# A change to a kernel

A Trainium2 kernel in raw Bass. Each change is traced through the code before it is run; then its result is given, and at the end why.

## The inputs

From the reference program:

~~~python
D_MODEL = 1024
BATCH = 1
SEQ = 2048
DEPTH = 1
DEC_BATCH = 1
DEC_SEQ = 64
PAST_LEN = 512
CHUNK = 64
EPS = 1e-6
NEG_INF = -1e30
A_HEADS = 8
A_KV_HEADS = 2
A_HEAD_DIM = 64
A_GROUP = A_HEADS // A_KV_HEADS
A_WIDTH = A_HEADS * A_HEAD_DIM
A_KV_WIDTH = A_KV_HEADS * A_HEAD_DIM
WINDOW = 128
WIN_CHUNKS = WINDOW // CHUNK
ROPE_DIM = A_HEAD_DIM // 4
ROPE_THETA = 500000.0
ATTN_SCALE = A_HEAD_DIM ** -0.5
B_HEADS = 4
B_KEY_DIM = 128
B_VAL_DIM = 128
B_KEY_WIDTH = B_HEADS * B_KEY_DIM
B_WIDTH = B_HEADS * B_VAL_DIM
COL_SIZES = (A_WIDTH, A_KV_WIDTH, A_KV_WIDTH, A_WIDTH,
             B_KEY_WIDTH, B_KEY_WIDTH, B_WIDTH, B_WIDTH,
             D_MODEL, D_MODEL)
W_IN_COLS = (A_WIDTH + 2 * A_KV_WIDTH + A_WIDTH + 2 * B_KEY_WIDTH
             + 2 * B_WIDTH + 2 * D_MODEL)
kernel_name = 'hybrid_swa_sink_hgrn2_gated_merge_stream_step'
_drawn_inputs = setup_inputs
def setup_inputs(seed: int = 0) -> dict:
    key = jax.random.key(seed)
    ks = jax.random.split(key, 16)
    f32 = jnp.float32
    nrm = jax.random.normal
    return {
        'x_prompt': nrm(ks[0], (BATCH, SEQ, D_MODEL), f32),
        'x_sample': nrm(ks[1], (DEC_BATCH, DEC_SEQ, D_MODEL), f32),
        'cache_attn_k': nrm(ks[2], (DEPTH, DEC_BATCH, WINDOW, A_KV_HEADS, A_HEAD_DIM), f32),
        'cache_attn_v': nrm(ks[3], (DEPTH, DEC_BATCH, WINDOW, A_KV_HEADS, A_HEAD_DIM), f32),
        'state_hgrn': 0.5 * nrm(ks[4], (DEPTH, DEC_BATCH, B_HEADS, B_KEY_DIM, B_VAL_DIM), f32),
        'norm_gain': 1.0 + 0.01 * nrm(ks[5], (DEPTH, D_MODEL), f32),
        'w_in': nrm(ks[6], (DEPTH, D_MODEL, W_IN_COLS), f32) * D_MODEL ** -0.5,
        'attn_sinks': 0.5 * nrm(ks[7], (DEPTH, A_HEADS), f32),
        'hgrn_lb_logits': 0.1 * nrm(ks[8], (DEPTH + 1, B_KEY_WIDTH), f32),
        'hgrn_norm_gain': 1.0 + 0.01 * nrm(ks[9], (DEPTH, B_WIDTH), f32),
        'w_branch_a': nrm(ks[10], (DEPTH, A_WIDTH, D_MODEL), f32) * A_WIDTH ** -0.5,
        'w_branch_b': nrm(ks[11], (DEPTH, B_WIDTH, D_MODEL), f32) * B_WIDTH ** -0.5,
        'w_out': nrm(ks[12], (DEPTH, D_MODEL, D_MODEL), f32) * D_MODEL ** -0.5,
        'final_norm_gain': 1.0 + 0.01 * nrm(ks[13], (D_MODEL,), f32),
    }
def setup_inputs(seed=0):
    import zlib
    import numpy as np
    out = dict(_drawn_inputs(seed))
    spreads = {}
    factors = {'norm_gain': 5.022, 'attn_sinks': 8.0, 'hgrn_norm_gain': 8.0, 'final_norm_gain': 5.483}
    for name, (base, spread) in spreads.items():
        noise = np.random.default_rng([zlib.crc32(name.encode()), seed]).standard_normal(out[name].shape)
        drawn = base * np.exp(spread * noise) if base else spread * noise
        out[name] = __import__('jax').numpy.asarray(drawn.astype(out[name].dtype))
    for name, factor in factors.items():
        out[name] = (out[name] * factor).astype(out[name].dtype)
    return out
~~~

## The kernel

This version passes the check below. Parts that the changes do not touch are left out, as marked.

~~~python
from collections import deque
from contextlib import ExitStack
import concourse.mybir as mybir
F32 = mybir.dt.float32
F32R = mybir.dt.float32r
BF16 = mybir.dt.bfloat16
I32 = mybir.dt.int32
ACT = mybir.ActivationFunctionType
ALU = mybir.AluOpType
AX = mybir.AxisListType
P = 128
D_MODEL = 1024
SEQ, DEC_SEQ = 2048, 64
CHUNK = 64
EPS = 1e-6
NEG_INF = -1e30
WINDOW = 128
HEAD_DIM = 64
A_KV = 2
A_GROUP = 4
ATTN_SCALE = HEAD_DIM ** -0.5
ROPE_DIM = HEAD_DIM // 4
ROPE_THETA = 500000.0
PAST_LEN = 512
B_HEADS = 4
CHUNKS = (SEQ + DEC_SEQ) // CHUNK
GROUPS = 3
NCH = CHUNKS // GROUPS
T = NCH * CHUNK
SUBS = [(0, 5), (5, NCH)]
HALF = max(b - a for a, b in SUBS) * CHUNK
KT = D_MODEL // P
TILES = [(i * P, min(P, T - i * P)) for i in range((T + P - 1) // P)]
NT = len(TILES)
MERGES = D_MODEL // P
START = 16
HT = T // 2
FIRST_PAIRS = 1
GATES = [f"{n}{j}" for n in ("ma", "mb") for j in range(MERGES)]
PLAIN = (["ak", "av", "bf0"] + [f"aq{j}" for j in range(A_GROUP)]
         + [f"{n}{h}" for h in range(B_HEADS) for n in ("bf", "bq", "bi", "bg")][1:]
         + [f"ag{j}" for j in range(A_GROUP)] + GATES[:2 * FIRST_PAIRS])
MIXED = GATES[2 * FIRST_PAIRS:]
BLOCKS = (PLAIN + MIXED + [f"wab{j}" for j in range(MERGES)]
          + [f"wo{hf}{kp}" for hf in range(2) for kp in range(KT // 2)])
NB, NP = len(BLOCKS), len(PLAIN)
BLOCK = {n: b for b, n in enumerate(BLOCKS)}
FIRST = 3
PAIRS = len(MIXED) // 2
OPS = []
for pair in range(PAIRS):
    OPS += [("a11", pair)] + [("s4", pair - 1)] * (pair > 0)
    OPS += [(n, pair) for n in ("a12", "s3", "a22", "s2", "s1")]
OPS.append(("s4", PAIRS - 1))
NO = len(OPS)
OP = {o: n for n, o in enumerate(OPS)}
OP_BANK = {"a11": 0, "a12": 0, "a22": 1, "s3": 2, "s2": 3, "s1": 4, "s4": 4}
AHEAD = 5
HALVES = 8
NAMES = ([(b, i) for b in range(NP) for i in range(2)] + [(o, 0) for o in OPS]
         + [(b, i) for b in range(NP + len(MIXED), NB) for i in range(2)])
UNITS = len(NAMES)
PART = {n: u for u, n in enumerate(NAMES)}
def ring():
    order, held = deque(range(HALVES)), {}
    loads, place, older, nth = [0] * HALVES, {}, {}, {}
    for g in range(GROUPS):
        for name in NAMES:
            if g == 0 and name == (OPS[0], 0):
                raw = [order.popleft() for _ in range(2)]
                below = [held[h] for h in raw]
            if g == 0 and name == (BLOCK["wab0"], 0):
                order.extendleft(reversed(raw))
                held[raw[0]], held[raw[1]] = "raw_1", "raw_2"
            h = order.popleft()
            order.append(h)
            u = g, *name
            place[u], older[u], held[h] = h, held.get(h), u
            if g or name[0] not in OP:
                loads[h] += 1
                nth[u] = loads[h]
    return place, older, nth, raw, below
PLACE, OLDER, NTH, RAW, BELOW_RAW = ring()
KEPT = {}
for n in NAMES:
    KEPT[0, *n] = 1 + sum(PLACE[u] == PLACE[0, *n] for u in KEPT)
X_STEPS = [("x_square", 0, 0), ("x_sum", 0, 0), ("x_square", 1, 0), ("x_split", 0, 0),
           ("x_sum", 1, 0), ("x_split", 1, 0)]
OUT_BANKS = [3, 4, 5, 0, 1, 2]
def steps(g):
    last, out = g == GROUPS - 1, []
    def block(n):
        return [(kind, n, s) for s in range(2) for kind in ("proj", "evac")]
    hgrn = [["kend_t0", "kend_t1"], ["v_t0", "v_t1"], ["scores_b0", "scores_b1"], ["update0"],
            [], ["read_out0", "read_out1"], [], ["sum_sq0", "sum_sq1"]]
    def recurrence(n, h):
        return [(k[:-1], h, int(k[-1])) for k in hgrn[n]] if h >= 0 else []
    out += [(kind, n, s) for s in range(2) for n in ("ak", "av", "bf0") for kind in ("proj", "evac")]
    for n in ["aq0", "aq1"]:
        out += block(n)
    out += [("v_win", r, 0) for r in range(3)] + [("k_win", 0, 0)]
    for n in ["aq2", "aq3"]:
        out += block(n)
    heads = [(f"{n}{h}", s) for h in range(B_HEADS) for n in ("bf", "bq", "bi", "bg") for s in range(2)]
    for n, half in list(enumerate(heads))[2:]:
        h, i, k = n // 8, n % 8, (n - 2) // 2
        out.append(("proj", *half))
        chunk = [("attend", k - 2, 0)] if n % 2 else [("probs_t", k - 2, 0), ("scores", k, 0)]
        parts = [[t for t in chunk if 0 <= t[1] < NCH], [("evac", *half)], recurrence(i, h - 1)]
        order = {0: (2, 0, 1), 3: (0, 1, 2)}.get(i, (0, 2, 1))
        out += [t for j in order for t in parts[j]]
        if n % 2 == 0:
            out += [(kind, c, 0) for kind, c in (("softmax", k), ("normalise", k - 1)) if 0 <= c < NCH]
        if i == 4:
            out.append(("keys", h, 0))
        if i == 0 and h >= 2:
            out.append(("finish", h - 2, 0))
    gates = [(f"ag{j}", s) for j in range(A_GROUP) for s in range(2)]
    for n, half in enumerate(gates):
        parts = [("evac", *half)], recurrence(n, B_HEADS - 1)
        out += [("proj", *half)] + (parts[1] + parts[0] if n == 1 else parts[0] + parts[1])
        if n == 4:
            out.append(("finish", B_HEADS - 2, 0))
    out.append(("t_mix", 0, 0))
    def prep(*ops):
        return [("prep", n, 0) for n in ops if g == 0 and n < NO]
    firsts = PLAIN[NP - 2 * FIRST_PAIRS:]
    for n, half in enumerate((m, s) for m in firsts for s in range(2)):
        out += [("proj", *half), ("evac", *half)]
        out += {2 * len(firsts) - 4: prep(0, 1), 2 * len(firsts) - 2: prep(2, 3)}.get(n, [])
        out += {1: [("t_high", 0, 0)], 2: [("t_high", 1, 0), ("t_high", 2, 0)]}.get(n, [])
    out += [("t_last", 0, 0)] + prep(4) + [("finish", B_HEADS - 1, 0)]
    for n in range(NO):
        out += prep(n + AHEAD) + [("prod", n, 0)]
        out += {NO - 3: [("fetch", 0, 0)], NO - 1: [("fetch", 1, 0), ("refill", 0, 0)]}.get(n, [])
    for j in range(MERGES):
        out += [(n, j, s) for n in ("ya", "yb") for s in range(2)]
    for p in range(KT):
        if not last:
            out += {0: X_STEPS[:1], 1: X_STEPS[1:2], 2: X_STEPS[2:4], 4: X_STEPS[4:]}.get(p, [])
        out.append(("out", p // 4, p % 4))
    return out
def banks(step):
    kind, a, b = step
    return {"v_win": [7 - a], "k_win": [4], "scores": [3, 4], "probs_t": [5], "attend": [6],
            "kend_t": [7 - b], "v_t": [7 - b], "scores_b": [7 - 2 * b], "update": [3, 4, 5, 6, 7],
            "read_out": [7 - b], "sum_sq": [7 - 2 * b], "x_sum": [6 + a]}.get(kind, [])
def plan(g, count):
    count, use, proj = list(count), {}, 0
    place = {}
    for s in steps(g):
        if s[0] in ("proj", "ya", "yb"):
            bs, proj = [proj % 3], proj + 1
        elif s[0] == "prod":
            bs = [OP_BANK[OPS[s[1]][0]]]
        elif s[0] == "out":
            bs = OUT_BANKS if s[2] == 0 else []
        else:
            bs = banks(s) if s[0] != "evac" else []
        place[s] = bs
        for b in bs:
            use[s, b] = count[b]
            count[b] += 1
    return use, place, count
PLAN = []
for group in range(GROUPS):
    PLAN.append(plan(group, PLAN[-1][2] if PLAN else [int(b in (6, 7)) for b in range(8)]))
UPDATE_BANKS = {5: [0, 2], 3: [4, 6], 4: [1, 3, 5, 7], 7: [8, 10], 6: [9]}
UPDATE_BANK = {c: b for b, cs in UPDATE_BANKS.items() for c in cs}
def program(nc, x, x_t, w, cache_k, cache_v, state, norm_gain, sinks, lb_logits, hgrn_gain, final_gain,
            rope_cos, rope_sin, causal, identity, first_mask, keep_state,
            y, win_k, win_v, state_first, state_last):
    ctx = ExitStack()
    base = (nc.sbuf_base + 31) // 32 * 32
    top = [base]
    def sb(name, shape, dt=F32, at=None):
        size = 2 if dt == BF16 else 4
        for n in shape[1:]:
            size *= n
        size = (size + 31) // 32 * 32
        if at is None:
            at = top[0]
            top[0] += size
        return nc.alloc_sbuf_tensor_at(name, shape, dt, offset=at), at, at + size
    def own(name, shape, dt=F32, at=None):
        return sb(name, shape, dt, at)[0]
    x_hi = own("x_hi", [P, KT, T], F32R)
    x_lo, at_x_lo, _ = sb("x_lo", [P, KT, T], F32R)
    x_raw = own("x_raw", [P, KT, T], F32, at_x_lo)
    ga_hi, at_ga_hi, _ = sb("ga_hi", [P, NCH, A_GROUP, CHUNK], F32R)
    gb_hi, at_gb_hi, _ = sb("gb_hi", [P, B_HEADS, T], F32R)
    ga_lo, at_ga_lo, _ = sb("ga_lo", [P, NCH, A_GROUP, CHUNK], F32R)
    gb_lo, at_gb_lo, _ = sb("gb_lo", [P, B_HEADS, T], F32R)
    q_rot = own("q_rot", [P, NCH, A_GROUP, CHUNK], F32, at_ga_hi)
    attn_o = own("attn_o", [P, NCH, A_GROUP, CHUNK], F32, at_ga_lo)
    q_dec = own("q_dec", [P, B_HEADS, T], F32, at_gb_hi)
    gate_b = own("gate_b", [P, B_HEADS, T], F32, at_gb_lo)
    res = own("res", [P, NT, D_MODEL], F32, at_ga_hi)
    w_unit, w_raw, w_at = [], [], []
    for h in range(HALVES):
        t, at, end = sb(f"w_unit{h}", [P, 2, KT // 2, P], F32R)
        w_unit.append(t)
        w_at.append(at)
        w_raw.append(own(f"w_raw{h}", [P, KT // 2, P], F32, (at + end) // 2))
    raw_1, raw_2 = [own(f"raw_{i + 1}", [P, KT, P], F32, w_at[RAW[i]]) for i in range(2)]
    parts = nc.dram_tensor("w_parts", (UNITS, P, 2, KT // 2, P), F32).ap()
# ... lines 207 to 226 left out
    f, at_f, _ = sb("f", [P, T + 1])
    prod = own("prod", [P, T])
    sq, at_sq, _ = sb("sq", [P, T])
    sq_lo = own("sq_lo", [P, T], F32R, at_sq)
    sq_hi, rs, ob = own("sq_hi", [P, T], F32R), own("rs", [P, T]), own("ob", [P, T])
    t_one = own("t_one", [P, 4, HT], F32, at_f)
    merged_bytes = 2 * MERGES * T * 4
    assert top[0] - region <= merged_bytes, (top[0] - region, merged_bytes)
# ... lines 235 to 255 left out
    top[0] = attn_at
    t_hi, at_t_hi, _ = sb("t_hi", [P, 3, 4, HT], F32R)
    t_lo, at_t_lo, _ = sb("t_lo", [P, 3, 4, HT], F32R)
    t_top = own("t_top", [P, 3, 4, HT], F32, at_t_hi)
    t_sum = own("t_sum", [P, 3, 4, HT], F32, at_t_lo)
    assert top[0] >= tables_end
    u_sum, at_u, _ = sb("u_sum", [P, 2, HT])
    v_sum = own("v_sum", [P, HT])
    raw = own("raw", [P, T], F32, at_u)
    scratch = own("scratch", [P, D_MODEL], F32, at_u)
    assert top[0] <= nc.sbuf_usable_end, (top[0], nc.sbuf_usable_end)
    pb = [nc.alloc_psum_tensor(f"bank{b}", [P, 512], F32) for b in range(8)]
    full = [nc.alloc_semaphore(f"bank{b}_full") for b in range(8)]
    read = [nc.alloc_semaphore(f"bank{b}_read") for b in range(8)]
    sem = nc.alloc_semaphore
    w_landed = [sem(f"w_landed{h}") for h in range(HALVES)]
    w_kept = [sem(f"w_kept{h}") for h in range(HALVES)]
    w_high, w_split = sem("w_high"), sem("w_split")
    piece_used = sem("piece_used")
    consts_in, consts_made = sem("consts_in"), sem("consts_made")
# ... lines 276 to 283 left out
    raw_in = [sem(f"raw_in{q}") for q in range(4)]
    s_made = sem("s_made")
    t_back, t_made, t_high, t_split, t_one_low = (sem("t_back"), sem("t_made"), sem("t_high"), sem("t_split"),
                                                  sem("t_one_low"))
    fgain_in = sem("fgain_in")
    sq_high, sq_split = sem("sq_high"), sem("sq_split")
# ... lines 290 to 302 left out
    def use(g, last, step, b):
        if g is None:
            return 0
        return PLAN[g][0][step, b]
    def wait_full(eng, g, last, step, b):
        eng.wait_ge(full[b], use(g, last, step, b) + 1)
    def wait_read(eng, g, last, step, b):
        eng.wait_ge(read[b], START + use(g, last, step, b) + 1)
    def wait_block_read(eng, g, last, name):
        halves = [("proj", name, s) for s in range(2)]
        if bank_of(g, halves[0]) != bank_of(g, halves[1]):
            wait_read(eng, g, last, halves[0], bank_of(g, halves[0]))
        wait_read(eng, g, last, halves[1], bank_of(g, halves[1]))
    def wait_bank_free(eng, g, last, step, b):
        eng.wait_ge(read[b], START + use(g, last, step, b))
    def bank_of(g, step):
        return PLAN[g][1][step][0]
    def sub(s):
        return SUBS[s][0] * CHUNK, SUBS[s][1] * CHUNK
    def wait_used(eng, u):
        g, name, i = u
        last = g == GROUPS - 1
        if name in OP:
            step = ("prod", OP[name], 0)
        elif BLOCKS[name].startswith("wo"):
            eng.wait_ge(piece_used, 8 * g + 4 * int(BLOCKS[name][2]) + int(BLOCKS[name][3]) + 1)
            return
        elif BLOCKS[name].startswith("wab"):
            step = ("ya" if i == 0 else "yb", int(BLOCKS[name][3:]), 1)
        else:
            step = ("proj", BLOCKS[name], 1)
        wait_full(eng, g, last, step, bank_of(g, step))
    def wait_kept(eng, u):
        if u[0] == 0:
            eng.wait_ge(w_kept[PLACE[u]], 16 * KEPT[u])
    def wait_op_done(eng, g, last, n):
        step = ("prod", n, 0)
        wait_full(eng, g, last, step, bank_of(g, step))
    def wait_ring(eng, n):
        u = OLDER[0, OPS[n], 0]
        wait_used(eng, u)
        wait_kept(eng, u)
    def high_of(u):
        return w_unit[PLACE[u]][:, 0]
    def low_of(u):
        return w_unit[PLACE[u]][:, 1]
    def op_source(n):
        return {"a11": raw_1[:, 0:4, :], "a12": raw_1[:, 4:8, :], "a22": raw_2[:, 4:8, :], "s1": raw_2[:, 0:4, :],
                "s4": raw_1[:, 4:8, :]}.get(OPS[n][0], w_raw[PLACE[0, OPS[n], 0]][:])
    def split_count(n):
        return PART[OPS[n], 0] + 1
    def groups(eng, body):
        for g in range(GROUPS):
            body(g, g == GROUPS - 1)
    def first_square(s, q):
        n = sub(s)[1] - sub(s)[0]
        tile, i = [[(x_sq, 0), (x_sq, 1), (x_acc, 1), (x_acc, 0)], [(x_sq, 0), (x_sq, 1), (x_acc, 1), (x_sq, 0)]][s][q]
        return tile[:, i, :, 0:n]
    def add_squares(eng, s, gn):
        n = sub(s)[1] - sub(s)[0]
        v = x_acc[:, s, :, 0:n]
        for q in range(1, 4):
            eng.wait_ge(x_squared[s], 4 * gn + q + 1)
            eng.tensor_tensor(v, v, x_sq[:, (3 * s + q - 1) % 2, :, 0:n], ALU.add).then_inc(x_added[s], 1)
            eng.wait_ge(x_added[s], 3 * gn + q)
        eng.tensor_tensor(v[:, 0], v[:, 0], v[:, 1], ALU.add).then_inc(x_summed[s], 1)
    block = ctx.enter_context(nc.Block())
    @block.sync
    def _(sp):
        def free(v):
            wait_used(sp, v)
            wait_kept(sp, v)
        def load_unit(g, name, i):
            u = g, name, i
            v, h = OLDER[u], PLACE[u]
            if v in ("raw_1", "raw_2"):
                n = OP["s4" if v == "raw_1" else "s1", PAIRS - 1]
                sp.wait_ge(w_split, split_count(n))
            elif v:
                free(v)
            if g:
                sp.dma_start(w_unit[h][:].bitcast(F32), parts[PART[name, i]]).then_inc(w_landed[h], 16)
            else:
                sp.dma_start(w_raw[h][:], w[name, :, 4 * i:4 * i + 4, :]).then_inc(w_landed[h], 16)
        def load_block(g, b):
            for i in range(2):
                load_unit(g, b, i)
        def load_pair(p):
            b = NP + 2 * p
            if p == 0:
                free(BELOW_RAW[0])
                free(BELOW_RAW[1])
            else:
                sp.wait_ge(s_made, 4 * p)
            sp.dma_start(raw_1[:, 0:4, :], w[b, :, 0:4, :]).then_inc(raw_in[0], 16)
            if p:
                sp.wait_ge(w_split, split_count(OP["a22", p - 1]))
            sp.dma_start(raw_2[:, 4:8, :], w[b + 1, :, 4:8, :]).then_inc(raw_in[3], 16)
            if p:
                sp.wait_ge(w_split, split_count(OP["s1", p - 1]))
            sp.dma_start(raw_2[:, 0:4, :], w[b + 1, :, 0:4, :]).then_inc(raw_in[2], 16)
            if p:
                sp.wait_ge(w_split, split_count(OP["s4", p - 1]))
            sp.dma_start(raw_1[:, 4:8, :], w[b, :, 4:8, :]).then_inc(raw_in[1], 16)
        def load_tables(g):
            sp.dma_start(cos[:], rope_cos[g]).then_inc(rope_in, 16)
            sp.dma_start(sin[:], rope_sin[g]).then_inc(rope_in, 16)
        def fetch_x(g, s):
            lo, hi = sub(s)
            for q in range(4):
                k = slice(2 * q, 2 * q + 2)
                sp.dma_start(x_raw[:, k, lo:hi], x_t[g, :, k, lo:hi]).then_inc(x_landed[s][q], 16)
        fetch_x(0, 0)
        sp.dma_start(gain[:], norm_gain).then_inc(gain_in, 16)
        load_block(0, 0)
        fetch_x(0, 1)
        load_block(0, 1)
        load_block(0, 2)
        for t, a in ((carry_k, cache_k), (carry_v, cache_v), (ident, identity), (caus, causal),
                     (gain_b, hgrn_gain), (sink, sinks), (carry_s, state)):
            sp.dma_start(t[:], a).then_inc(consts_in, 16)
        load_block(0, 3)
        load_tables(0)
        def body(g, last):
            sp.wait_ge(row_max, START + NCH * g)
            sp.dma_start(amask[:], first_mask[g]).then_inc(flags_in, 16)
            sp.wait_ge(last_made, START + B_HEADS * g)
            sp.dma_start(keep[:], keep_state[g]).then_inc(flags_in, 16)
            for b in range(HALVES // 2, NP):
                load_block(g, b)
            if g == 0:
                for p in range(PAIRS):
                    load_pair(p)
            else:
                for o in OPS:
                    load_unit(g, o, 0)
            for j in range(MERGES):
                load_block(g, BLOCK[f"wab{j}"])
                if j == 3:
                    sp.dma_start(fgain[:], final_gain).then_inc(fgain_in, 16)
                    if not last:
                        fetch_x(g + 1, 0)
                        fetch_x(g + 1, 1)
                        load_tables(g + 1)
            for i in range(KT):
                load_block(g, BLOCK[f"wo{i // 4}{i % 4}"])
                if i == 3:
                    s = ("yb", MERGES - 1, 1)
                    wait_full(sp, g, last, s, bank_of(g, s))
                    for i, (t0, n) in enumerate(TILES):
                        sp.dma_start(res[0:n, i, :], x[g, t0:t0 + n, :]).then_inc(res_in[i], 16)
            if not last:
                for b in range(HALVES // 2):
                    load_block(g + 1, b)
            for i, (t0, n) in enumerate(TILES):
                sp.wait_ge(y_made, NT * g + i + 1)
                sp.dma_start(y[g, t0:t0 + n, :], res[0:n, i, :]).then_inc(y_out, 16)
        groups(sp, body)
        sp.wait_ge(y_out, START + 16 * NT * GROUPS)
        sp.wait_ge(windows_out, 16 * 4 * GROUPS)
        sp.wait_ge(first_out, START + 16 * B_HEADS * GROUPS)
        sp.wait_ge(last_out, START + 16 * B_HEADS * GROUPS)
    @block.gpsimd
    def _(pool):
# ... lines 467 to 469 left out
        def low(name, i):
            u = 0, name, i
            pool.wait_ge(w_high, PART[name, i] + 1)
            source = op_source(OP[name]) if name in OP else w_raw[PLACE[u]][:]
            pool.tensor_tensor(low_of(u), source, high_of(u).bitcast(F32), ALU.subtract).then_inc(w_split, 1)
        def x_back(dst, k, t):
            v = slice(4 * k, 4 * k + 4), slice(HT * t, HT * t + HT)
            pool.tensor_tensor(dst, x_hi[:, v[0], v[1]].bitcast(F32), x_lo[:, v[0], v[1]].bitcast(F32),
                               ALU.add).then_inc(t_back, 1)
        def body(g, last):
            for u, name in enumerate(NAMES):
                if g == 0 and u >= 2 * FIRST:
                    low(*name)
                if name == (BLOCK["ag0"], 1):
                    wait_read(pool, g, last, ("attend", NCH - 1, 0), 6)
                    pool.wait_ge(windows_out, 16 * 4 * (g + 1))
                    pool.wait_ge(f_used, START + B_HEADS * (g + 1))
                    x_back(t_sum[:, 2], 1, 1)
                    x_back(t_top[:, 0], 0, 1)
                if name == (BLOCK["wo03"], 1) and not last:
                    add_squares(pool, 1, g + 1)
# ... lines 491 to 499 left out
    def _(act):
        links = [0]
        def link(ins):
            links[0] += 1
            ins.then_inc(act_step, 1)
            act.wait_ge(act_step, links[0])
        kept = [0]
        def keep_to(part):
            while kept[0] <= part:
                u = 0, *NAMES[kept[0]]
                act.wait_ge(w_split, kept[0] + 1)
                act.dma_start(parts[kept[0]], w_unit[PLACE[u]][:].bitcast(F32)).then_inc(w_kept[PLACE[u]], 16)
                kept[0] += 1
        def high(b):
            for i in range(2):
                u = 0, b, i
                act.wait_ge(w_landed[PLACE[u]], 16 * NTH[u])
                act.activation(high_of(u), w_raw[PLACE[u]][:], ACT.Copy).then_inc(w_high, 1)
        def op_high(n):
            op, p = OPS[n]
            wait_ring(act, n)
            if op in ("a11", "a12", "a22"):
                act.wait_ge(raw_in[{"a11": 0, "a12": 1, "a22": 3}[op]], 16 * (p + 1))
            else:
                act.wait_ge(s_made, 4 * p + (1 if op == "s3" else 4))
            act.activation(high_of((0, OPS[n], 0)), op_source(n), ACT.Copy).then_inc(w_high, 1)
            keep_to(PART[OPS[n], 0] - 2)
        def prepare_x(step, g, gn, last):
            kind, s, _ = step
# ... lines 529 to 554 left out
            else:
                for q in range(4):
                    k = slice(2 * q, 2 * q + 2)
                    act.wait_ge(x_scaled, 8 * gn + 4 * s + q + 1)
                    act.activation(x_hi[:, k, lo:hi], x_raw[:, k, lo:hi], ACT.Copy).then_inc(x_high, 1)
        act.dma_start(logit[:], lb_logits).then_inc(logit_in, 16)
        act.wait_ge(lb_max, 1)
# ... lines 562 to 571 left out
        def body(g, last):
            act.sem_clear(act_step)
            links[0] = 0
            def ahead(n):
                b = BLOCK[n] + 2
                if g == 0 and FIRST <= b < NB and (b < NP or BLOCK[n] >= NP):
                    high(b)
                    keep_to(PART[b, 0] - 2)
                elif g == 0 and b >= NB:
                    keep_to(PART[BLOCK[n] + 1, 1] if BLOCK[n] + 1 < NB else UNITS - 1)
            for step in steps(g):
# ... lines 583 to 633 left out
                elif kind == "v_win":
                    cs = range(4 * a, min(4 * a + 4, NCH))
                    b = banks(step)[0]
                    wait_full(act, g, last, step, b)
                    act.activation(v_win[:, cs[0]:cs[-1] + 1, :], pb[b][:, 0:P * len(cs)].rearrange(
                        "p (c d) -> p c d", d=P), ACT.Copy).then_inc(read[b], 1)
                elif kind == "k_win":
# ... lines 641 to 698 left out
                elif kind == "sum_sq":
# ... lines 700 to 702 left out
                    act.activation(rs[:, lo:hi], pb[b][:, 0:hi - lo], ACT.Sqrt, scale=1.0 / P,
                                   bias=eps[:]).then_inc(read[b], 1)
                elif kind == "t_high":
                    act.wait_ge(t_made, 4 * g + (4 if a else 2))
                    act.activation(t_hi[:, a], t_sum[:, a], ACT.Copy).then_inc(t_high, 1)
                elif kind == "t_last":
                    done = ("proj", PLAIN[-1], 1)
                    wait_full(act, g, last, done, bank_of(g, done))
                    act.activation(x_hi[:, 0:4, HT:T], t_one[:], ACT.Copy).then_inc(t_high, 1)
                elif kind == "prep":
                    op_high(a)
                elif kind == "fetch":
                    if g == 0:
                        high(BLOCK[f"wab{a}"])
                elif kind == "prod":
                    op, p = OPS[a]
                    bank = bank_of(g, step)
                    q = p + FIRST_PAIRS
                    br, j = q // 4, 2 * (q % 4)
                    if op == "a11":
                        wait_full(act, g, last, step, bank)
                        if q == 4:
                            act.wait_ge(finished, START + B_HEADS * (g + 1))
                        act.activation(u_sum[:, p % 2, :], pb[bank][:, 0:HT], ACT.Copy).then_inc(read[bank], 1)
                    elif op == "a12":
                        wait_full(act, g, last, step, bank)
                        act.activation(sig[:, br, j, 0:HT], pb[bank][:, 0:HT], ACT.Sigmoid).then_inc(read[bank], 1)
                    elif op in ("s2", "s1", "s4"):
                        mixed = ("prod", OP["a22", p], 0) if op == "s2" else step
                        wait_read(act, g, last, mixed, bank_of(g, mixed))
                        v = sig[:, br, j, HT:T] if op == "s4" else sig[:, br, j + 1, (HT if op == "s1" else 0):][:, 0:HT]
                        act.activation(v, v, ACT.Sigmoid).then_inc(gates_made, 1)
                elif kind == "ya" and s == 0:
# ... lines 736 to 750 left out
    def _(dve):
        links = [0]
        def link(ins):
            links[0] += 1
            ins.then_inc(dve_step, 1)
            dve.wait_ge(dve_step, links[0])
        def prepare_x(step, g, gn, last):
# ... lines 758 to 766 left out
            elif kind == "x_split":
# ... lines 768 to 770 left out
                def x_low(q):
                    k = slice(2 * q, 2 * q + 2)
                    dve.wait_ge(x_high, 8 * gn + 4 * s + q + 1)
                    dve.tensor_tensor(x_lo[:, k, lo:hi], x_raw[:, k, lo:hi], x_hi[:, k, lo:hi].bitcast(F32),
                                      ALU.subtract).then_inc(x_split, 1)
                for q in range(4):
                    for kt in (2 * q, 2 * q + 1):
# ... lines 778 to 793 left out
        dve.tensor_tensor(logit[:], logit[:], lb[:, None, :].broadcast_to([P, 2, 4]),
                          ALU.subtract).then_inc(lb_max, 1)
        dve.wait_ge(lb_exp, 1)
        link(dve.tensor_tensor(lb[:], logit[:, 0, :], logit[:, 1, :], ALU.add))
# ... lines 798 to 805 left out
        def split(hi, lo, val):
            link(dve.tensor_copy(hi, val))
            return dve.tensor_tensor(lo, val, hi.bitcast(F32), ALU.subtract)
        def final_norm(g, i):
            n = TILES[i][1]
            dve.wait_ge(fgain_in, 16 * (g + 1))
            dve.wait_ge(y_root, NT * g + i + 1)
            link(dve.reciprocal(yss[0:n, i:i + 1], yss[0:n, i:i + 1]))
            dve.scalar_tensor_tensor(out=res[0:n, i, :], in0=res[0:n, i, :], scalar=yss[0:n, i:i + 1],
                                     in1=fgain[0:n, :], op0=ALU.mult, op1=ALU.mult).then_inc(y_made, 1)
        def rotate(dst, first):
            v = "p (c t) -> p c t"
            link(dve.tensor_tensor(dst, raw[:].rearrange(v, t=CHUNK), cos[:].rearrange(v, t=CHUNK), ALU.mult))
            link(dve.stream_shuffle(swap[:], raw[:], [i ^ (ROPE_DIM // 2) for i in range(32)]))
            dve.tensor_tensor(swap[:], swap[:], sin[:], ALU.mult).then_inc(raw_free, 1)
            dve.wait_ge(raw_free, START + first)
            return dve.tensor_tensor(dst, dst, swap[:].rearrange(v, t=CHUNK), ALU.add)
        def body(g, last):
            dve.sem_clear(dve_step)
            links[0] = 0
            for step in steps(g):
                kind, a, s = step
                if kind == "evac":
# ... lines 829 to 852 left out
                    elif n == "bf" and s == 1:
# ... lines 854 to 859 left out
                        link(dve.memset(f[:, 0:T + 1:CHUNK], 0.0))
                        link(dve.tensor_tensor_scan(prod[:], f[:, 0:T], start_f[:], 0.0, ALU.mult, ALU.add))
                        link(dve.tensor_copy(decay[:, h, :], prod[:, CHUNK - 1:T:CHUNK]))
                    elif n == "bq":
                        h = int(a[2:])
                        wait_full(dve, g, last, step, bank)
                        dve.tensor_tensor(q_dec[:, h, lo:hi], src, prod[:, lo:hi], ALU.mult).then_inc(read[bank], 1)
                    elif n == "bg":
                        h = int(a[2:])
# ... lines 869 to 883 left out
                elif kind == "keys":
# ... lines 885 to 888 left out
                    dve.tensor_tensor_scan(rev[:, ::-1], f[:, T:0:-1], end_one[:, ::-1],
                                           0.0, ALU.mult, ALU.add).then_inc(f_used, 1)
                    link(dve.reciprocal(inv[:], prod[:]))
                    dve.wait_ge(f_used, START + B_HEADS * g + h + 1)
                    link(dve.tensor_tensor(inv[:], inv[:], keyb[:], ALU.mult))
# ... lines 894 to 926 left out
                    if h and s == 0:
                        wait_full(dve, g, last, ("read_out", h - 1, 1), 6)
                    wait_full(dve, g, last, step, b)
                    link(dve.memset(pad[:], 0.0))
                    if s == 0:
                        dve.copy_predicated(sc_t[:, 0:4, :], caus[:, None, :].broadcast_to([P, 4, P]),
                                            pb[b][:].rearrange("p (i t) -> p i t", i=4)).then_inc(read[b], 1)
                    else:
                        dve.copy_predicated(sc_t[:, 4, :], caus[:], pb[b][:, 0:P])
                        dve.copy_predicated(sc_t[0:CHUNK, 5, 0:CHUNK], caus[0:CHUNK, 0:CHUNK],
                                            pb[b][0:CHUNK, P:P + CHUNK]).then_inc(read[b], 1)
                elif kind == "update":
                    h = a
                    if h:
                        wait_full(dve, g, last, ("read_out", h - 1, 1), 6)
                    dve.wait_ge(first_out, START + 16 * (B_HEADS * g + h))
                    dve.wait_ge(last_out, START + 16 * (B_HEADS * g + h))
                    link(dve.tensor_copy(st[:, 0, :], carry_s[:, h, :]))
                    for c in range(NCH):
                        b = UPDATE_BANK[c]
                        i = UPDATE_BANKS[b].index(c)
                        if i == 0:
                            wait_full(dve, g, last, step, b)
                        dst = carry_s[:, h, :] if c == NCH - 1 else s_first[:] if c == 0 else st[:, c + 1, :]
                        ins = dve.scalar_tensor_tensor(
                            out=dst, in0=st[:, c, :], scalar=decay[:, h, c:c + 1],
                            in1=pb[b][:, i * P:(i + 1) * P], op0=ALU.mult, op1=ALU.add)
                        if c == 0:
                            ins.then_inc(first_made, 1)
                            dve.wait_ge(first_made, B_HEADS * g + h + 1)
                            dve.wait_ge(flags_in, 32 * (g + 1))
                            link(dve.memset(st[:, 1, :], 0.0))
                            link(dve.copy_predicated(st[:, 1, :], keep[:].broadcast_to([P, P]), s_first[:]))
                        elif c == NCH - 1:
                            ins.then_inc(last_made, 1)
                            dve.wait_ge(last_made, START + B_HEADS * g + h + 1)
                            dve.sem_inc(read[b], 1)
                        elif c == UPDATE_BANKS[b][-1]:
                            ins.then_inc(read[b], 1)
                            wait_read(dve, g, last, step, b)
                        else:
                            link(ins)
                elif kind == "read_out" and s == 1:
                    dve.wait_ge(sq_high, B_HEADS * g + a + 1)
                    dve.tensor_tensor(sq_lo[:], sq[:], sq_hi[:].bitcast(F32), ALU.subtract).then_inc(sq_split, 1)
                elif kind == "finish":
                    h = a
                    wait_read(dve, g, last, ("sum_sq", h, 0), 7)
                    wait_read(dve, g, last, ("sum_sq", h, 1), 5)
                    dve.wait_ge(ob_copied, 2 * (B_HEADS * g + h + 1))
                    wait_block_read(dve, g, last, f"bg{h}")
                    link(dve.reciprocal(rs[:], rs[:]))
                    link(dve.scalar_tensor_tensor(out=ob[:], in0=ob[:], scalar=gain_b[:, h:h + 1], in1=rs[:],
                                                  op0=ALU.mult, op1=ALU.mult))
                    link(dve.tensor_tensor(ob[:], ob[:], gate_b[:, h, :], ALU.mult))
                    split(gb_hi[:, h, :], gb_lo[:, h, :], ob[:]).then_inc(finished, 1)
                elif kind == "t_mix":
                    def back(dst, k, t):
                        v = slice(4 * k, 4 * k + 4), slice(HT * t, HT * t + HT)
                        return dve.tensor_tensor(dst, x_hi[:, v[0], v[1]].bitcast(F32),
                                                 x_lo[:, v[0], v[1]].bitcast(F32), ALU.add)
                    dve.wait_ge(t_back, 2 * g + 2)
                    back(t_sum[:, 1], 1, 0)
                    link(back(t_top[:, 1], 0, 0))
                    dve.tensor_tensor(t_one[:], t_top[:, 0], t_top[:, 1], ALU.subtract).then_inc(t_made, 1)
                    dve.tensor_tensor(t_sum[:, 0], t_sum[:, 2], t_top[:, 0], ALU.subtract).then_inc(t_made, 1)
                    dve.wait_ge(t_made, 4 * g + 2)
                    dve.tensor_tensor(t_sum[:, 2], t_sum[:, 2], t_one[:], ALU.subtract).then_inc(t_made, 1)
                    dve.wait_ge(t_made, 4 * g + 3)
                    dve.tensor_tensor(t_sum[:, 1], t_sum[:, 1], t_sum[:, 2], ALU.subtract).then_inc(t_made, 1)
                elif kind == "t_high":
                    dve.wait_ge(t_high, 4 * g + a + 1)
                    dve.tensor_tensor(t_lo[:, a], t_sum[:, a], t_hi[:, a].bitcast(F32),
                                      ALU.subtract).then_inc(t_split, 1)
                elif kind == "t_last":
                    dve.wait_ge(t_high, 4 * g + 4)
                    dve.tensor_tensor(x_lo[:, 0:4, HT:T], t_one[:], x_hi[:, 0:4, HT:T].bitcast(F32),
                                      ALU.subtract).then_inc(t_one_low, 1)
                elif kind == "prep" and OPS[a][0] == "s3":
                    n, p = a, OPS[a][1]
                    wait_ring(dve, n)
                    dve.wait_ge(raw_in[0], 16 * (p + 1))
                    dve.wait_ge(raw_in[2], 16 * (p + 1))
                    dve.tensor_tensor(w_raw[PLACE[0, OPS[n], 0]][:], raw_1[:, 0:4, :], raw_2[:, 0:4, :],
                                      ALU.subtract).then_inc(s_made, 1)
                elif kind == "prep" and OPS[a][0] == "s2":
                    n, p = a, OPS[a][1]
                    s_two = w_raw[PLACE[0, OPS[n], 0]][:]
                    dve.wait_ge(raw_in[3], 16 * (p + 1))
                    dve.wait_ge(s_made, 4 * p + 1)
                    dve.tensor_tensor(raw_2[:, 0:4, :], raw_2[:, 0:4, :], raw_2[:, 4:8, :], ALU.add).then_inc(s_made, 1)
                    wait_ring(dve, n)
                    dve.wait_ge(s_made, 4 * p + 2)
                    dve.tensor_tensor(s_two, raw_2[:, 0:4, :], raw_1[:, 0:4, :], ALU.subtract).then_inc(s_made, 1)
                    dve.wait_ge(s_made, 4 * p + 3)
                    dve.wait_ge(w_split, split_count(OP["a12", p]))
                    dve.tensor_tensor(raw_1[:, 4:8, :], raw_1[:, 4:8, :], s_two, ALU.subtract).then_inc(s_made, 1)
                elif kind == "prod" and OPS[a][0] in ("s2", "s1", "s4"):
                    op, p = OPS[a]
                    q = p + FIRST_PAIRS
                    br, j = q // 4, 2 * (q % 4)
                    u = u_sum[:, p % 2, :]
                    def take(dst, add, of):
                        at = ("prod", OP[of, p], 0)
                        b = bank_of(g, at)
                        wait_full(dve, g, last, at, b)
                        dve.tensor_tensor(dst, add, pb[b][:, 0:HT], ALU.add).then_inc(read[b], 1)
                        if of in ("s2", "s3"):
                            wait_read(dve, g, last, at, b)
                    if op == "s2":
                        wait_read(dve, g, last, ("prod", OP["a11", p], 0), 0)
                        take(u, u, "s2")
                        take(v_sum[:], u, "s3")
                        take(sig[:, br, j + 1, 0:HT], v_sum[:], "a22")
                    elif op == "s1":
                        take(sig[:, br, j + 1, HT:T], v_sum[:], "s1")
                    else:
                        take(sig[:, br, j, HT:T], u, "s4")
                elif kind == "refill" and not last:
                    wait_op_done(dve, g, last, NO - 1)
                    dve.memset(start_f[:], 0.0)
                    link(dve.memset(end_one[:], 0.0))
                    link(dve.memset(end_one[:, CHUNK - 1:T:CHUNK], 1.0))
                elif kind == "ya":
                    bank = bank_of(g, step)
                    lo, hi = sub(s)
                    v = sig[:, 0, a, lo:hi]
                    wait_full(dve, g, last, step, bank)
                    if a % 2 == 0 and s == 0:
                        n = sum(o[0] in ("s2", "s1", "s4") for o in OPS[:OP["s4", 4 + a // 2 - FIRST_PAIRS] + 1])
                        dve.wait_ge(gates_made, 3 * PAIRS * g + n)
                    dve.tensor_tensor(v, v, pb[bank][:, 0:hi - lo], ALU.mult).then_inc(read[bank], 1)
                elif kind == "yb":
                    bank = bank_of(g, step)
                    lo, hi = sub(s)
                    va, vv = sig[:, 0, a, lo:hi], sig[:, 1, a, lo:hi]
                    wait_full(dve, g, last, step, bank)
                    dve.tensor_tensor(vv, vv, pb[bank][:, 0:hi - lo], ALU.mult).then_inc(read[bank], 1)
                    wait_read(dve, g, last, step, bank)
                    wait_read(dve, g, last, ("ya", a, s), bank_of(g, ("ya", a, s)))
                    link(dve.tensor_tensor(va, va, vv, ALU.add))
                    split(m_hi[:, a, lo:hi], m_lo[:, a, lo:hi], va).then_inc(merged, 1)
                elif kind == "out" and s == 3:
                    for i, (t0, n) in enumerate(TILES):
                        b = OUT_BANKS[i]
                        r = res[0:n, i, 512 * a:512 * a + 512]
                        wait_full(dve, g, last, ("out", a, 0), b)
                        dve.wait_ge(res_in[i], 16 * (g + 1))
# ... lines 1075 to 1087 left out
    def _(pe):
        def three_pass(out, w_h, w_l, m_h, m_l, first, last_of_bank, **more):
            pe.matmul(out, w_h, m_h, start=first, stop=False, **more)
            pe.matmul(out, w_h, m_l, start=False, stop=False, **more)
            return pe.matmul(out, w_l, m_h, start=False, stop=last_of_bank, **more)
        def x_side(op, k):
            old = {"a11": (0, 0), "a12": (4, 0), "s1": (0, HT), "s4": (4, HT)}
            if op in old:
                k0, t0 = old[op]
                return [t[:, k0 + k, t0:t0 + HT] for t in (x_hi, x_lo)]
            q = {"s3": 0, "a22": 1, "s2": 2}[op]
            return [t[:, q, k, :] for t in (t_hi, t_lo)]
        def wait_unit(u):
            if u in KEPT:
                pe.wait_ge(w_split, PART[u[1:]] + 1)
            else:
                pe.wait_ge(w_landed[PLACE[u]], 16 * NTH[u])
# ... lines 1105 to 1127 left out
        def body(g, last):
            for step in steps(g):
                kind, a, s = step
                if kind == "proj":
# ... lines 1132 to 1135 left out
                    for k in range(KT):
# ... lines 1137 to 1141 left out
                        ins = three_pass(pb[bank][:, 0:hi - lo], high_of(u)[:, k % 4, :], low_of(u)[:, k % 4, :],
                                         x_hi[:, k, lo:hi], x_lo[:, k, lo:hi], k == 0, k == KT - 1)
                    ins.then_inc(full[bank], 1)
                elif kind == "prod":
                    op, p = OPS[a]
                    bank = bank_of(g, step)
                    u = g, OPS[a], 0
                    wait_unit(u)
                    if p == 0 and op in ("s3", "a22", "s2"):
                        pe.wait_ge(t_split, 3 * g + {"s3": 1, "a22": 2, "s2": 3}[op])
                    if p == 0 and op == "s1":
                        pe.wait_ge(t_one_low, g + 1)
                    wait_bank_free(pe, g, last, step, bank)
                    for k in range(4):
                        ins = three_pass(pb[bank][:, 0:HT], high_of(u)[:, k, :], low_of(u)[:, k, :],
                                         *x_side(op, k), k == 0 and op not in ("a12", "s4"), k == 3,
                                         skip_group_check=True)
# ... lines 1159 to 1313 left out
def rope_tables():
    import numpy as np
    half = ROPE_DIM // 2
    inv = np.power(np.float32(ROPE_THETA), -np.arange(half, dtype=np.float32) * np.float32(2.0 / ROPE_DIM))
    pos = np.concatenate([PAST_LEN + np.arange(DEC_SEQ), np.arange(SEQ)]).astype(np.float32)
    ang = (inv.astype(np.float32)[:, None] * pos[None, :]).astype(np.float32).astype(np.float64)
    cos = np.ones((HEAD_DIM, pos.size), np.float32)
    sin = np.zeros((HEAD_DIM, pos.size), np.float32)
    cos[:half], cos[half:ROPE_DIM] = np.cos(ang), np.cos(ang)
    sin[:half], sin[half:ROPE_DIM] = -np.sin(ang), np.sin(ang)
    return [np.ascontiguousarray(np.tile(t, (A_KV, 1)).reshape(P, GROUPS, T).transpose(1, 0, 2))
            for t in (cos, sin)]
# ... lines 1326 to 1328 left out
    def heads(rows):
        return rows.reshape(A_KV, A_GROUP, HEAD_DIM, -1).transpose(1, 0, 2, 3).reshape(A_GROUP, P, -1)
    def tiled(cols):
        return cols.reshape(KT, P, P).transpose(1, 0, 2)
# ... lines 1333 to 1379 left out
OUTPUTS = {
# ... lines 1381 to 1383 left out
def kernel(**inputs):
# ... lines 1385 to 1389 left out
    args = {n: nc.dram_tensor(f"in_{n}", a.shape, mybir.dt.from_np(a.dtype), kind="ExternalInput").ap()
            for n, a in arrays.items()}
    outs = {n: nc.dram_tensor(f"out_{n}", shape, F32, kind="ExternalOutput").ap() for n, shape in OUTPUTS.items()}
# ... lines 1393 to 1403 left out
~~~

## The check

Each version is built for the chip and then run in the instruction-level simulator with its race detector on. The run must end, and the outputs must be finite and agree with the reference within bounds. A version can fail by a data race, a semaphore race, a deadlock, NaN or inf, wrong values, a read of memory that it has not written, or a refusal by the build. The simulator fills memory that was never written with NaN and refuses most reads of bytes that still belong to an earlier tile.

## Change 1, to the kernel above

~~~diff
--- before.py
+++ after.py
@@ -127,11 +127,14 @@
     firsts = PLAIN[NP - 2 * FIRST_PAIRS:]
     for n, half in enumerate((m, s) for m in firsts for s in range(2)):
         out += [("proj", *half), ("evac", *half)]
-        out += {2 * len(firsts) - 4: prep(0, 1), 2 * len(firsts) - 2: prep(2, 3)}.get(n, [])
-        out += {1: [("t_high", 0, 0)], 2: [("t_high", 1, 0), ("t_high", 2, 0)]}.get(n, [])
-    out += [("t_last", 0, 0)] + prep(4) + [("finish", B_HEADS - 1, 0)]
-    for n in range(NO):
-        out += prep(n + AHEAD) + [("prod", n, 0)]
+        if n == 2 * len(firsts) - 4:
+            out += prep(0, 1)
+        out += {1: [("t_high", 0, 0)], 2: [("t_high", 1, 0), ("t_high", 2, 0), ("t_low", 0, 0)]}.get(n, [])
+        if n == 2 * len(firsts) - 2:
+            out += prep(2, 3) + [("t_low", 1, 0), ("t_low", 2, 0)]
+    out += [("t_last", 0, 0), ("prod", 0, 0)] + prep(4) + [("t_low", 3, 0)] + prep(5) + [("finish", B_HEADS - 1, 0)]
+    for n in range(1, NO):
+        out += ([("prod", n, 0)] + prep(n + AHEAD))[::1 if OPS[n][0] == "a11" else -1]
         out += {NO - 3: [("fetch", 0, 0)], NO - 1: [("fetch", 1, 0), ("refill", 0, 0)]}.get(n, [])
     for j in range(MERGES):
         out += [(n, j, s) for n in ("ya", "yb") for s in range(2)]
@@ -393,7 +396,8 @@
                 free(BELOW_RAW[0])
                 free(BELOW_RAW[1])
             else:
-                sp.wait_ge(s_made, 4 * p)
+                sp.wait_ge(s_made, 4 * p - 1)
+                sp.wait_ge(w_split, split_count(OP["a11", p - 1]))
             sp.dma_start(raw_1[:, 0:4, :], w[b, :, 0:4, :]).then_inc(raw_in[0], 16)
             if p:
                 sp.wait_ge(w_split, split_count(OP["a22", p - 1]))
@@ -994,14 +998,14 @@
                     dve.tensor_tensor(t_sum[:, 2], t_sum[:, 2], t_one[:], ALU.subtract).then_inc(t_made, 1)
                     dve.wait_ge(t_made, 4 * g + 3)
                     dve.tensor_tensor(t_sum[:, 1], t_sum[:, 1], t_sum[:, 2], ALU.subtract).then_inc(t_made, 1)
-                elif kind == "t_high":
+                elif kind == "t_low" and a == 3:
+                    dve.wait_ge(t_high, 4 * g + 4)
+                    dve.tensor_tensor(x_lo[:, 0:4, HT:T], t_one[:], x_hi[:, 0:4, HT:T].bitcast(F32),
+                                      ALU.subtract).then_inc(t_one_low, 1)
+                elif kind == "t_low":
                     dve.wait_ge(t_high, 4 * g + a + 1)
                     dve.tensor_tensor(t_lo[:, a], t_sum[:, a], t_hi[:, a].bitcast(F32),
                                       ALU.subtract).then_inc(t_split, 1)
-                elif kind == "t_last":
-                    dve.wait_ge(t_high, 4 * g + 4)
-                    dve.tensor_tensor(x_lo[:, 0:4, HT:T], t_one[:], x_hi[:, 0:4, HT:T].bitcast(F32),
-                                      ALU.subtract).then_inc(t_one_low, 1)
                 elif kind == "prep" and OPS[a][0] == "s3":
                     n, p = a, OPS[a][1]
                     wait_ring(dve, n)
~~~

### Trace

1. The hunks.
   - `steps`, first loop: `prep(0, 1)` stays at n = 0. At n = 2, `t_high` 1 and 2 move ahead of `prep(2, 3)`, and new kind `t_low` 0, 1, 2 appears.
   - `steps`, tail: `prod` 0 comes before `prep(4)`, then `t_low` 3, `prep(5)`, `finish`. The loop starts at 1, and an a11 op runs `prod` before `prep`.
   - `load_pair`: the wait `s_made >= 4*p` becomes `4*p - 1` plus `w_split` for a11 of the previous pair. It guards raw_1 and raw_2.
   - DVE: the `t_high` and `t_last` branches become `t_low` (a < 3) and `t_low` (a == 3). They touch t_sum, t_lo, t_one, x_lo, t_split and t_one_low.

2. Step enumeration. MIXED has 14 names, so PAIRS = 7 and NO = 49. OPS: a11 0, a12 1, s3 2, a22 3, s2 4, s1 5; a11 6, s4 7, a12 8, s3 9, a22 10, s2 11, s1 12; a11 13; last pair 41..48. Preps issued: 0,1 | 2,3 | 4 | 5 | then n+5 for n = 1..48, which gives 6..48. None is lost or doubled. `[::-1]` puts prep first for every op but a11, as before. For g > 0 the prep list is empty and only `prod` remains. `prod` 0 is emitted once, outside the loop. `{NO - 3: ...}` keys 46 and 48 are still reached.

3. Bank plan. `plan` counts uses in step order. `t_low`, `prep`, `finish` and `t_last` take no banks, since `banks` returns [] for them, and `prod` 0 still precedes `prod` 1 and follows proj ma1. PE's own sequence is unchanged, so every `full`/`read` count is unchanged.

4. Does DVE lose a t_high step? The ACT branch `kind == "t_high"` stays and gives `t_high` 4g+1, 4g+2, 4g+3; `t_last` gives 4g+4. DVE now waits 4g+a+1 in `t_low` a, and 4g+4 in `t_low` 3. The test `a == 3` stands before the general branch, so `t_lo[:, 3]` is never indexed. t_split reaches 3g+1, +2, +3 in order 0, 1, 2, matching PE's s3, a22, s2. Each producer stands before its waiter in the step list.

5. Aliases of t_hi with t_top and t_lo with t_sum. ACT's `t_high` 0 overwrites t_top[0] after `t_made` 4g+2; its readers are t_one (first increment) and t_sum[0] (second). `t_high` 1 overwrites t_top[1] after 4g+4; its reader is the first increment. Delayed `t_low` 0 subtracts t_hi[0] from t_sum[0] in place; no later write of t_sum[0] or t_hi[0] lies between. t_sum[1] is read by ACT before `t_high` 4g+2, and only then does DVE overwrite it; t_sum[2] likewise with 4g+3. Moving ACT's `t_high` 1, 2 before prep 2, 3 removes only the ordering those preps gave in group 0; in groups 1 and 2 there are no preps and the relative order was already this one.

6. x_lo and t_one. `t_low` 3 writes `x_lo[:, 0:4, HT:T]`, which proj matmuls read. ACT's `t_last` first waits for full of proj ma1 half 1, and `t_high` 4g+4 carries that to DVE. t_one takes 4*352*4 = 5632 bytes from at_f; f (2848 padded) plus prod (2816) are 5664, so sq, rs and ob are outside. DVE prep 4 and `finish` write neither f nor prod. PE's s1 waits `t_one_low` g+1, now incremented after prep 4.

7. Could prep 4 now delay `t_low` 3 for ever? DVE prep 4 waits raw_in[3] 16, s_made 1, the ring, and `w_split` of op 1. The ring: six halves circulate, so ops 0..5 follow (ag3,0), (ag3,1), (ma0,0), (ma0,1), (ma1,0), (ma1,1). Op 4 needs proj ma1 half 1 full and (ma1,0) kept. `keep_to` in prep 1 goes to part 2NP-1, which covers it. Op 1's high is prep 1 on ACT at n = 0, and Pool follows. None of these needs t_one_low or `finish`.

8. ACT now waits for PE's `prod` 0 before prep 4. PE needs w_split for op 0 (ACT prep 0, then Pool) and bank 0 free from its last evacuation, which precedes. a11 reads `x_hi[:, 0:4, 0:HT]`, untouched by `t_last`. No dependence on prep 4. Prep 5 (s1) then waits s_made 4, DVE's last act in prep 4, and (ma1,1) kept, already issued. DVE's prep 4 waits for nothing after ACT's prep 3. No cycle.

9. Is u_sum free when ACT writes it earlier? u_sum lies over raw and scratch. `finish` uses rs, ob, gain_b, gate_b, gb_hi and gb_lo, so moving it relative to `prod` 0 meets none of these bytes. ACT never waited for `finish` before q = 4 (p = 3), and that `finished` wait is still in the a11 branch; `finish` precedes it on DVE.

10. Middle trip, n = 6: ACT does `prod` 6, then prep 11 (s2, pair 1). PE's `prod` 6 needs op 6 split (prep 6 at n = 1) and bank 0 read after a12 of pair 0, done by ACT at `prod` 1. PE's `prod` 5 needs t_one_low, already given. DVE prep 11 waits op 5 used, op 8 split (prep 8 at n = 3) and s_made 7. ACT's prep 11 then finds s_made 8. Trip n = 41 is alike with prep 46: its ring wait is `prod` 40, before PE's `prod` 41. The `high`/`low` order remains unit order, so the `w_high` and `w_split` thresholds still name the right unit.

11. `load_pair(1)`: raw_1[0:4] was read by a11 high (ACT) and low (Pool), by s3 (s_made 1) and by s_two (s_made 3). New waits: s_made 3 and w_split of a11. Pool's low waited for ACT's high, so all four reads end first. The fourth s_made operation writes raw_1[4:8] from raw_1[4:8] and s_two, both elsewhere. For p = 6: s_made 23 = 4*5+3, consistent.

12. The later loads leaned on s_made 4p too. raw_2[4:8] is read by a22 (split wait) and by the add at s_made 2, below 3. raw_2[0:4] waits for the s1 split, whose high waited s_made 4. raw_1[4:8] waits for the s4 split, also behind s_made 4. All hold.

13. Can s_made 5 overtake s_made 4 now that SP waits only for 3? The pair 1 s3 on DVE waits raw_in[2] 32; that load followed w_split of s1, which followed s_made 4. The order remains. raw_in[0] goes from 16 to 32 only after ACT's a11 wait (behind w_split) and DVE's s3 wait (behind s_made), so no older wait can see the later increment.

14. Operands: no new shapes, engines or allocations. The subtracts are the same SBUF operations on DVE. Whether a left-out branch has a catch-all for unknown kinds is not printed; on PE and ACT `t_low` would have to fall into one.

15. Weighing: no fault found. The riskiest access is the earlier DMA into raw_1[0:4], closed by `sp.wait_ge(s_made, 4 * p - 1)` with the `w_split` wait on a11. The next is the in-place t_lo write, closed by `dve.wait_ge(t_high, 4 * g + a + 1)`. The forecast is that the version passes.

Verdict before the run: it passes the check (chance of passing: 92 in 100).

### Result

The version passed the check. It also gave the right result on a Trainium2 chip.

## Why change 1 passed

A near version failed with a data race:

~~~text
RaceCondition: Single-core race (core 0)
WRITE(raw_1_77) without proper synchronization with prior op READ(raw_1_77) which is Pool instruction #64, but this WRITE is only synchronized with Pool instructions through #63. The current op is SDMA packets on HWDGE queue of SP (qSPDynamicHW) engines 0,1,2,3,4,5,6,7,8,9,10,11,12,13,14,15 (#80 on engine 0).
Prior Instruction I-1264 :  PL TensorTensor wait:S[w_high]>=57 out=[dt.float32r@w_unit2_65_set+512:[[1024, 128], [1, 512]]] in=[dt.float32@raw_1_77_set:[[1024, 128], [1, 512]], dt.float32@w_unit2_65_set:[[1024, 128], [1, 512]]] op=AluOpType.subtract  update:S[w_split]++1
[cut]
~~~

From that version to this one:

~~~diff
--- before.py
+++ after.py
@@ -398,4 +398,5 @@
             else:
                 sp.wait_ge(s_made, 4 * p - 1)
+                sp.wait_ge(w_split, split_count(OP["a11", p - 1]))
             sp.dma_start(raw_1[:, 0:4, :], w[b, :, 0:4, :]).then_inc(raw_in[0], 16)
             if p:
~~~

The riskiest edit is the earlier reload of `raw_1[:, 0:4, :]` for the next pair. The old wait, `s_made >= 4 * p`, also covered Pool. DVE's fourth `s_made` operation of a pair follows `dve.wait_ge(w_split, split_count(OP["a12", p]))`, and Pool's in-order a11 split precedes its a12 split. At `4 * p - 1` only s3, the raw_2 add and s_two are proven done, and none of them waits for Pool's a11 subtract, which reads the same half of raw_1. The added `sp.wait_ge(w_split, split_count(OP["a11", p - 1]))` restores that edge. The split follows ACT's high through `w_high`, so ACT's read is closed too.

The near version lacks exactly that line. Its message names an SP-queue write of raw_1 against a Pool subtract with `w_high>=57`. With NP = 28, `PART` of the first a11 is 56, so this is pair 0's a11 low, and its place, `w_unit2`, agrees. "Only synchronized with Pool instructions through #63" says that the read in #64 was left uncovered. The rule, that a reload must be ordered after every reader, comes from the code and the message. The later reloads keep waits on the a22, s1 and s4 splits. The `t_low` steps keep their `t_high` waits and still feed `t_split` and `t_one_low` in the order PE expects.

The trace in hindsight. The forecast was right. Step 11 decided it: four readers of `raw_1[:, 0:4, :]`, two closed by `s_made` 3 and two by the a11 split. It did not spell out that the old wait reached Pool through DVE's a12 split wait, which is why the second new line is needed. Recounted: NP 28, NO 49, ring distance 6, `s_made` 23 at p = 6, and 5632 bytes of t_one against 5664. Step 14 rested on left-out dispatch lines for `t_low` on PE and ACT; the pass shows no harm from them there. The cycle doubts of steps 7, 8 and 10 and the counter order of step 13 are settled for the simulator by its pass; the correct chip result is one reported outcome.

To carry over. When a wait before a buffer reload is lowered to an earlier count, list every reader of those bytes on every engine and check which ones the old count covered only indirectly, through a wait its incrementing instruction stood behind.
